# A change to a kernel

A Trainium2 kernel in Tile. Each change is traced through the code before it is run; then its result is given, and at the end why.

## The inputs

From the reference program:

~~~python
D_MODEL = 1024
BATCH = 1
SEQ = 512
DEPTH = 1
N_HEADS = 8
HEAD_DIM = 64
N_KV_GROUPS = 2
HEADS_PER_GROUP = N_HEADS // N_KV_GROUPS
ATTN_WIDTH = N_HEADS * HEAD_DIM
KV_WIDTH = N_KV_GROUPS * HEAD_DIM
CMP_BLOCK = 32
CMP_STRIDE = 16
CMP_HIDDEN = 128
SEL_BLOCK = 64
SEL_TOP = 16
WINDOW = 512
Q_CHUNK = 64
FORCE_BONUS = 1.0e4
NEG_INF = -1.0e30
CONV_CH = 512
CONV_WIDTH = 31
FFN_DIM = 2816
FFN_CONV_WIDTH = 3
NORM_EPS = 1e-6
IN_SIZES = (ATTN_WIDTH, KV_WIDTH, KV_WIDTH, KV_WIDTH, KV_WIDTH, KV_WIDTH, KV_WIDTH,
            3 * N_HEADS, 2 * CONV_CH, 2 * D_MODEL)
N_IN = sum(IN_SIZES)
DEPTH_2 = 2
GRID_W = 64
Q_BLOCK = 128
EPS = 1e-6
ROPE_THETA = 10000.0
A_HEADS = 8
A_KV_HEADS = 2
A_GROUPS = A_HEADS // A_KV_HEADS
A_Q = A_HEADS * HEAD_DIM
A_KV = A_KV_HEADS * HEAD_DIM
A_OUT = A_Q
B_HEADS = 8
B_NOPE = 64
B_ROPE = 32
B_V = 64
B_Q_LORA = 256
B_KV_LORA = 128
B_OUT = B_HEADS * B_V
C_HEADS = 16
C_KV_HEADS = 4
C_GROUPS = C_HEADS // C_KV_HEADS
WINDOW_2 = 128
def setup_inputs(seed=0):
    out = dict(first_inputs(seed))
    for name, value in second_inputs(seed + 1).items():
        if name != "x":
            out[name + "_2"] = value
    return out
def setup_inputs(seed=0):
    import zlib
    import numpy as np
    out = dict(_drawn_inputs(seed))
    spreads = {}
    factors = {'cmp_pe_k': 8.0,
     'cmp_pe_v': 2.926,
     'conv_dw_b': 3.756,
     'conv_ln_g': 2.813,
     'conv_ln_b': 7.92,
     'ffn_dw_b': 4.115,
     'norm_w_2': 8.0,
     'ada_b_2': 4.52,
     'a_q_norm_2': 8.0,
     'a_k_norm_2': 8.0,
     'b_q_lora_norm_2': 8.0,
     'b_kv_lora_norm_2': 8.0,
     'b_w_uq_2': 3.18,
     'b_w_uk_2': 3.374,
     'c_sink_2': 8.0,
     'final_norm_2': 2.842}
    for name, (base, spread) in spreads.items():
        noise = np.random.default_rng([zlib.crc32(name.encode()), seed]).standard_normal(out[name].shape)
        drawn = base * np.exp(spread * noise) if base else spread * noise
        out[name] = __import__('jax').numpy.asarray(drawn.astype(out[name].dtype))
    for name, factor in factors.items():
        out[name] = (out[name] * factor).astype(out[name].dtype)
    return out
~~~

## The kernel

This version passes the check below.

~~~python
from contextlib import ExitStack
import numpy as np
import concourse.bacc as bacc
import concourse.bass as bass
import concourse.tile as tile
from concourse import mybir
from concourse.bass_utils import run_bass_kernel_spmd
F32 = mybir.dt.float32
F32R = mybir.dt.float32r
I32 = mybir.dt.int32
AF = mybir.ActivationFunctionType
OP = mybir.AluOpType
AX = mybir.AxisListType
S = 512
D = 1024
KT = D // 128
FFN = 2816
FT = FFN // 128
EPS = 1e-6
BIG = 1e30
VEC = {}
for _name, _n in (("g1", 8), ("g2", 8), ("fg", 8), ("fn", 8), ("c", 8), ("nw", 16), ("adab", 48),
                  ("cw", 124), ("cb", 4), ("lng", 4), ("lnb", 4), ("fw", 132), ("fb", 44),
                  ("cqg", 2), ("ckvg", 1), ("pek", 16), ("pev", 16)):
    VEC[_name] = (sum(n for _, n in VEC.values()), _n)
NVEC = sum(n for _, n in VEC.values())
CST = []
for _part in ((("ident", 128), ("sl1", 8), ("sl2", 16), ("rowok", 1)),
              (("causal", 512), ("cmp", 128)),
              (("window", 384), ("axc", 256), ("axs", 256), ("rtc", 128), ("rts", 128))):
    _d = {}
    for _name, _n in _part:
        _d[_name] = (sum(n for _, n in _d.values()), _n)
    CST.append(_d)
NCST = [sum(n for _, n in d.values()) for d in CST]
def build(ctx, tc, I, out):
    nc = tc.nc
    PE, A, V, G = nc.tensor, nc.scalar, nc.vector, nc.gpsimd
    count = [0]
    pools = {}
    PSUM = bass.MemoryType.PSUM
    def pool(name, bufs, space=None):
        p = tc.tile_pool(name=name, bufs=bufs) if space is None else tc.tile_pool(name=name, bufs=bufs, space=space)
        pools[name] = ctx.enter_context(p)
    for name, bufs in (("k", 1), ("x", 8), ("h", 47), ("m", 8), ("p", 10), ("t", 6), ("wr", 2), ("wh", 4),
                       ("wl", 4), ("b", 2), ("r", 1), ("s", 8), ("z", 4)):
        pool(name, bufs)
    BANKS = (("pg", 2), ("ps", 2), ("pt", 3), ("po", 1))
    for name, bufs in BANKS:
        pool(name, bufs, PSUM)
    def new(p, shape=(128, 512), dt=F32, tag=None):
        count[0] += 1
        return pools[p].tile(list(shape), dt, tag=tag or p, name=f"{p}{count[0]}")
    def f(ap):
        return ap.bitcast(F32)
    cst = [new("k", (128, NCST[0]), tag="cst"), None, None]
    vec = new("k", (128, NVEC), tag="vec")
    row = new("k", (128, 144), tag="row")
    X = [new("x") for _ in range(KT)]
    nc.sync.dma_start(X[0], I["xT"][0:128, :])
    nc.sync.dma_start(vec[:, 0:8], I["vec"][:, 0:8])
    def cv(name, i=0, n=1):
        o = VEC[name][0] + i
        return vec[:, o:o + n]
    def cc(name, i=0, n=None):
        for t, d in zip(cst, CST):
            if name in d:
                o, m = d[name]
                return t[:, o + i:o + i + (m if n is None else n)]
    def load_constants(z):
        cst[z] = new("k", (128, max(NCST[1:])), tag="cstz")
        nc.sync.dma_start(cst[z][:, 0:NCST[z]], I[f"cst{z}"])
    ident = cc("ident")
    ones = new("k", (128, 128), tag="ones")
    V.memset(ones, 1.0)
    wpools = [[("t", "wh", "wl", G), ("t", "wh", "wl", V), ("wr", "wh", "wl", G)]]
    wcount = [0]
    def wload(src, kt, n, p=None):
        wcount[0] += 1
        pr, ph, pl, eng = wpools[0][wcount[0] % len(wpools[0])]
        if p:
            ph, pl = p
        raw = new(pr, (128, 512))
        hi = new(ph, (128, 512), F32R)
        lo = new(pl, (128, 512), F32R)
        z = kt * n
        nc.sync.dma_start(raw[:, :z], src.rearrange("p k n -> p (k n)"))
        A.activation(hi[:, :z], raw[:, :z], AF.Copy)
        eng.tensor_sub(lo[:, :z], raw[:, :z], f(hi[:, :z]))
        return [(hi[:, i * n:(i + 1) * n], lo[:, i * n:(i + 1) * n]) for i in range(kt)]
    def wsplit(src, kt, n, p=None):
        w = []
        step = max(1, 512 // n)
        for k in range(0, kt, step):
            w += wload(src[:, k:min(kt, k + step), :], min(kt, k + step) - k, n, p[k // step] if isinstance(p, list) else p)
        return w
    def mm3(ps, ls, rs, start=True, stop=True):
        n = len(ls)
        for i, ((lh, ll), (rh, rl)) in enumerate(zip(ls, rs)):
            PE.matmul(ps, ll, rh, start=start and i == 0, stop=False)
            PE.matmul(ps, lh, rl, start=False, stop=False)
            PE.matmul(ps, lh, rh, start=False, stop=stop and i == n - 1)
    gcount = [0]
    WIDE = [x for x in ("pg", "ps") for _ in range(dict(BANKS)[x])]
    WIDE = WIDE[::2] + WIDE[1::2]
    def gemm_bank():
        return new("pg")
    def wide_bank():
        gcount[0] += 1
        return new(WIDE[gcount[0] % len(WIDE)])
    def split(src, scale=None, lo_engine=None, shape=(128, 512), p="h"):
        hi = new(p, shape, F32R)
        lo = new(p, shape, F32R)
        if scale is None:
            A.activation(hi, src, AF.Copy)
            (lo_engine or V).tensor_sub(lo, src, f(hi))
        else:
            A.activation(hi, src, AF.Copy, scale=scale)
            V.scalar_tensor_tensor(lo, src, scale, f(hi), op0=OP.mult, op1=OP.subtract)
        return hi, lo
    def newton(x):
        n = x.shape[1]
        y = new("s", (128, 20))[:, :n]
        t = new("s", (128, 20))[:, :n]
        V.tensor_scalar(y.bitcast(I32), x.bitcast(I32), -0.5, float(0x5F3759DF), op0=OP.mult, op1=OP.add)
        for _ in range(3):
            V.tensor_mul(t, y, y)
            V.scalar_tensor_tensor(t, t, -0.5, x, op0=OP.mult, op1=OP.mult)
            V.scalar_tensor_tensor(y, t, 1.5, y, op0=OP.add, op1=OP.mult)
        return y
    def rsqrt(src, scale, eps):
        x = new("s", (128, 20))[:, :src.shape[1]]
        V.tensor_scalar(x, src, scale, eps, op0=OP.mult, op1=OP.add)
        return newton(x)
    def row_bcast(col, tag="ps"):
        ps = new(tag)
        for i in range(col.shape[1]):
            PE.matmul(ps[:, i * 128:(i + 1) * 128], col[:, i:i + 1].to_broadcast([128, 128]), ident,
                      start=True, stop=True)
        return ps
    def to_sbuf(ps, tag="R"):
        t = new("r", tag=tag)
        V.tensor_copy(t, ps)
        return t
    class Squares:
        def __init__(self, a=0, b=512):
            self.c = slice(a, b)
            self.acc = self.last = None
        def put(self, t):
            if self.acc is None:
                self.acc = t
            else:
                if self.last is not None:
                    if not self.own:
                        t0, self.acc = self.acc, new("z", (128, 542))[:, 0:512]
                        V.tensor_add(self.acc[:, self.c], t0[:, self.c], self.last[:, self.c])
                        self.own = True
                    else:
                        V.tensor_add(self.acc[:, self.c], self.acc[:, self.c], self.last[:, self.c])
                self.last = t
        own = False
        def add(self, src, scale=1.0):
            t = new("p")
            A.activation(t[:, self.c], src[:, self.c], AF.Square, scale=scale)
            self.put(t)
        def sums(self):
            st = new("ps")
            n = 0
            for i in range(self.c.start, self.c.stop, 128):
                PE.matmul(st[:, n:n + 1], self.acc[:, i:i + 128], ones[:, 0:1], start=True, stop=False)
                PE.matmul(st[:, n:n + 1], self.last[:, i:i + 128], ones[:, 0:1], start=False, stop=True)
                n += 1
            return st[:, 0:n]
    def stack_q(src, r0, scale):
        st = new("h", dt=F32R)
        o = 64 - r0
        A.activation(st[r0:r0 + 64], src[r0:r0 + 64], AF.Copy, scale=scale)
        V.scalar_tensor_tensor(st[o:o + 64], src[r0:r0 + 64], scale, f(st[r0:r0 + 64]),
                               op0=OP.mult, op1=OP.subtract)
        return st
    def stack_k(src, r0, n=512, dst=None):
        kh, kl = dst or (new("h", dt=F32R), new("h", dt=F32R))
        o = 64 - r0
        A.activation(kh[r0:r0 + 64, :n], src[r0:r0 + 64, :n], AF.Copy)
        V.tensor_sub(kl[r0:r0 + 64, :n], src[r0:r0 + 64, :n], f(kh[r0:r0 + 64, :n]))
        A.activation(kh[o:o + 64, :n], src[r0:r0 + 64, :n], AF.Copy)
        V.tensor_copy(kl[o:o + 64, :n], f(kl[r0:r0 + 64, :n]))
        return kh, kl
    def stack_v(src, heads, dst):
        s3 = src.rearrange("p (h d) -> p h d", d=64)
        A.activation(dst[:, :, 0:64], s3, AF.Copy)
        V.tensor_sub(dst[:, :, 64:128], s3, f(dst[:, :, 0:64]))
    def transpose_bank(parts):
        ps = new("pt")
        n = 0
        for src, o in parts:
            PE.transpose(ps[:, o:o + 128], src, ident)
            n = max(n, o + 128)
        hi = new("t", dt=F32R)
        lo = new("t", dt=F32R)
        A.activation(hi[:, :n], ps[:, :n], AF.Copy)
        V.tensor_sub(lo[:, :n], ps[:, :n], f(hi[:, :n]))
        return hi, lo
    def pv(o, v, pt, a, b, pa, start, stop):
        for z, t in enumerate(pt):
            PE.matmul(o[:, a:b], v, t[:, pa:pa + b - a], start=start and z == 0, stop=stop and z == 1)
    def o_half(o, head, dst):
        r0 = 64 * (head % 2)
        z = 64 - r0
        t = new("t")
        A.activation(t[r0:r0 + 64], o[z:z + 64], AF.Copy)
        V.tensor_add(dst[r0:r0 + 64], o[r0:r0 + 64], t[r0:r0 + 64])
    xg = []
    w0 = []
    for k in range(KT):
        if k:
            nc.sync.dma_start(X[k], I["xT"][k * 128:(k + 1) * 128, :])
        hi = new("h", dt=F32R)
        lo = new("h", dt=F32R)
        A.activation(hi, X[k], AF.Copy, scale=cv("g1", k))
        V.scalar_tensor_tensor(lo, X[k], cv("g1", k), f(hi), op0=OP.mult, op1=OP.subtract)
        xg.append((hi, lo))
        if k in (0, 2, 4, 6):
            w0 += wload(I["w_q"][k // 4][:, 2 * k % 8:2 * k % 8 + 4, :], 4, 128, ("m", "m"))
    pkv = []
    for b in range(2):
        pkv.append(gemm_bank())
        mm3(pkv[b], w0[8 * b:8 * b + 8], xg)
    total = Squares()
    for k in range(KT):
        total.add(X[k])
    nc.sync.dma_start(cst[0], I["cst0"])
    r1 = rsqrt(total.sums(), 1.0 / D, EPS)
    R1 = to_sbuf(row_bcast(r1, "pt"))
    def gemm(src, xs, kt=KT, bank=gemm_bank):
        w = wsplit(src, kt, 128)
        ps = bank()
        mm3(ps, w, xs)
        return ps
    def windows(ps, pe):
        t = new("p")
        V.tensor_mul(t, ps, R1)
        th, tl = split(t, p="p")
        Z = []
        for z in range(2):
            zh = new("h", (128, 8, 64), F32R)
            zl = new("h", (128, 8, 64), F32R)
            pz = pe[:, 8 * z:8 * z + 8]
            A.activation(zh[:, :, 63], pz, AF.Copy)
            V.tensor_sub(zl[:, :, 63], pz, f(zh[:, :, 63]))
            for zz, ss in ((zh, th), (zl, tl)):
                V.tensor_scalar(zz[:, :, 31], pz, 0.0, None, op0=OP.mult)
                for g in range(2):
                    for o in range(2):
                        dst = zz[64 * o:64 * o + 64, :, g * 32:g * 32 + 31]
                        src = f(ss[64 * g:64 * g + 64, 16 * o:16 * o + 496]).rearrange("p (n r) -> p r n", r=16)
                        src = src[:, 8 * z:8 * z + 8, :]
                        if zz is zh:
                            V.tensor_copy(dst, src)
                        else:
                            A.activation(dst, src, AF.Copy)
            Z += [(zh[:, r, :], zl[:, r, :]) for r in range(8)]
        return Z
    def compressed(Z, w1):
        hp = gemm_bank()
        for r in range(0, 16, 2):
            wcount[0] += 1
            pr, p, _, eng = wpools[0][wcount[0] % len(wpools[0])]
            raw = new(pr, (128, 2, 128))
            w = new(("wh", "wl")[r // 2 % 2], (128, 2, 256), F32R)
            nc.sync.dma_start(raw, w1[:, r:r + 2, :])
            A.activation(w[:, :, 0:128], raw, AF.Copy)
            eng.tensor_sub(w[:, :, 128:256], raw, f(w[:, :, 0:128]))
            for i in range(2):
                for z in range(2):
                    PE.matmul(hp[0:64, 0:256], Z[r + i][z], w[:, i, :], start=r + i + z == 0, stop=r + i + z == 16)
        t = new("p")
        A.activation(t[0:64, 0:256], hp[0:64, 0:256], AF.Copy)
        hp = gemm_bank()[:, 0:64]
        for z in range(2):
            PE.matmul(hp, t[0:64, z * 128:(z + 1) * 128], ident[0:64, 0:64], start=z == 0, stop=z == 1)
        pc = new("s", (128, 1))
        V.tensor_copy(pc, hp[:, 63:64])
        hid = new("p", (128, 64))
        A.activation(hid, hp, AF.Gelu_apprx_tanh, bias=pc)
        V.memset(hid[:, 31:32], 0.0)
        V.memset(hid[:, 63:64], 0.0)
        hh, hl = split(hid, shape=(128, 64), p="p")
        return hh, hl
    KB = []
    wk = [wsplit(I["w_q"][2 + b], KT, 128) for b in range(2)]
    wv = wsplit(I["w_v"], KT, 280, ("m", "h"))
    nc.sync.dma_start(vec[:, 8:NVEC], I["vec"][:, 8:NVEC])
    w2r = new("z", (128, 542))[:, 0:128]
    nc.sync.dma_start(w2r[:, 0:64], I["cmp_k_w2"])
    nc.sync.dma_start(w2r[:, 64:128], I["cmp_v_w2"])
    w2h, w2l = split(w2r, shape=(128, 128), p="z")
    w2k, w2v = [(w2h[:, i:i + 64], w2l[:, i:i + 64]) for i in (0, 64)]
    ZK = windows(pkv[0], cv("pek", 0, 16))
    ZV = windows(pkv[1], cv("pev", 0, 16))
    for b in range(2):
        ps = new("ps")
        mm3(ps, wk[b], xg)
        t = new("p")
        V.tensor_mul(t, ps, R1)
        KB.append([stack_k(t, 0), stack_k(t, 64)])
    def natural(w, xs, n, i, bank=gemm_bank):
        ps = bank()
        mm3(ps[:, 0:n], [(xh[:, i * 128:(i + 1) * 128], xl[:, i * 128:(i + 1) * 128]) for xh, xl in xs], w)
        return ps
    load_constants(1)
    nc.sync.dma_start(row, I["row"])
    VB = []
    GN = new("k", (128, 4, 24), tag="gates")
    for i in range(4):
        ps = natural(wv, xg, 280, i)
        t = new("p")
        A.activation(t[:, 0:280], ps[:, 0:280], AF.Copy, scale=r1[:, i:i + 1])
        vt = new("h", (128, 4, 128), F32R)
        stack_v(t[:, 0:256], 4, vt)
        VB.append(vt)
        A.activation(GN[:, i, :], t[:, 256:280], AF.Sigmoid)
    zs, conv = [], []
    def conv_input(c):
        pa = gemm(I["w_u"][2 * c], xg)
        ta = new("p")
        V.tensor_mul(ta, pa, R1)
        pgt = gemm(I["w_u"][2 * c + 1], xg)
        tg = new("p")
        V.tensor_mul(tg, pgt, R1)
        A.activation(tg, tg, AF.Sigmoid)
        z = new("z", (128, 542))
        V.memset(z[:, 0:30], 0.0)
        G.tensor_mul(z[:, 30:542], ta, tg)
        zs.append(z)
        y = new("h")
        A.activation(y, z[:, 0:512], AF.Identity, bias=cv("cb", c), scale=cv("cw", c * 31))
        conv.append(y)
    def query_pair(m):
        ps = gemm(I["w_q"][4 + m], xg)
        t = new("p")
        V.tensor_mul(t, ps, R1)
        return [stack_q(t, 0, 0.125), stack_q(t, 64, 0.125)]
    def group_compressed(g, q):
        bias = new("b")
        b4 = bias.rearrange("p (i h n) -> p i h n", i=4, h=4)
        for i in range(4):
            G.tensor_tensor(b4[:, i], cc("cmp", i * 32, 32).unsqueeze(1).to_broadcast([128, 4, 32]),
                            cc("sl1", 4 * g, 4).unsqueeze(2).to_broadcast([128, 4, 32]), op=OP.mult)
        p = new("p")[:, 0:512]
        p3 = p.rearrange("p (a n) -> p a n", n=32)
        for y in range(2):
            ps = new("ps")
            for i in range(2):
                for h in range(4):
                    o = i * 256 + h * 64
                    PE.matmul(ps[:, o:o + 64], q[h][:, (2 * y + i) * 128:(2 * y + i + 1) * 128], KC[:, g],
                              start=True, stop=True)
            s4 = ps.rearrange("p (a z n) -> p a z n", z=2, n=32)
            pa = p3[:, 8 * y:8 * y + 8]
            V.tensor_tensor(pa, s4[:, :, 0], bias.rearrange("p (a n) -> p a n", n=32)[:, 8 * y:8 * y + 8], op=OP.add)
            V.tensor_tensor(pa, pa, s4[:, :, 1], op=OP.add)
        mx = new("s", (128, 16))
        sm = new("s", (128, 16))
        V.tensor_reduce(out=mx, in_=p3, op=OP.max, axis=AX.X)
        V.tensor_tensor(p3, p3, mx.unsqueeze(2).to_broadcast([128, 16, 32]), op=OP.subtract)
        A.activation(p, p, AF.Exp)
        V.tensor_reduce(out=sm, in_=p3, op=OP.add, axis=AX.X)
        V.reciprocal(sm, sm)
        s3 = sm.rearrange("p (i h) -> p i h", i=4)
        V.tensor_tensor(s3, s3, GN[:, :, 12 * g:12 * g + 12:3], op=OP.mult)
        V.tensor_scalar(sm[:, 0:4], sm[:, 0:4], cc("rowok"), None, op0=OP.mult)
        G.tensor_tensor(p3, p3, sm.unsqueeze(2).to_broadcast([128, 16, 32]), op=OP.mult)
        ct = new("pt")
        for i in range(4):
            PE.transpose(ct[:, i * 128:(i + 1) * 128], p[:, i * 128:(i + 1) * 128], ident)
        return split(ct)
    QG = [query_pair(0)]
    hk = compressed(ZK, I["cmp_k_w1"])
    kp = gemm_bank()
    mm3(kp[0:64, 0:64], [w2k], [hk])
    KC = new("k", (128, 2, 2, 32), F32R, "kc")
    k3 = kp[0:64, 0:64].rearrange("p (g n) -> p g n", g=2)
    A.activation(KC[0:64, :, 0], k3, AF.Copy)
    V.tensor_sub(KC[0:64, :, 1], k3, f(KC[0:64, :, 0]))
    V.tensor_copy(KC[64:128], f(KC[0:64]))
    QG[0] += query_pair(1)
    hv = compressed(ZV, I["cmp_v_w1"])
    VC = []
    for g in range(2):
        vp = gemm_bank()
        mm3(vp[0:32, 0:64], [(hv[0][:, g * 32:g * 32 + 32], hv[1][:, g * 32:g * 32 + 32])], [w2v])
        vt = new("k", (128, 1, 128), F32R, tag=f"vc{g}")
        stack_v(vp[0:32, 0:64], 1, vt[0:32])
        for q in range(1, 4):
            V.tensor_copy(vt[32 * q:32 * q + 32], f(vt[0:32]))
        VC.append(vt)
    conv_input(0)
    def b1_scores(h, b, q, bias):
        g = h // 4
        u = [new("p"), new("p"), new("p")]
        P = [u[0][:, 0:128], u[1][:, 0:256], u[0][:, 128:512], u[2][:, 0:512]]
        for i in range(4):
            w = (i + 1) * 128
            ps = new("ps")
            for z in range(2):
                PE.matmul(ps[:, :w], q[:, i * 128:(i + 1) * 128], KB[b][g][z][:, :w], start=z == 0, stop=z == 1)
            nm = new("s", (128, 2))
            sm = new("s", (128, 2))
            p = P[i]
            V.tensor_tensor_reduce(out=p, in0=ps[:, :w], in1=bias[:, (3 - i) * 128:512], op0=OP.add, op1=OP.min,
                                   scale=-1.0, scalar=3e38, accum_out=nm[:, 0:1])
            A.activation(p, p, AF.Exp, bias=nm[:, 0:1], scale=-1.0, accum_out=sm[:, 0:1])
            V.reciprocal(sm[:, 1:2], sm[:, 0:1])
            V.tensor_mul(sm[:, 1:2], sm[:, 1:2], GN[:, i, h * 3 + 1 + b:h * 3 + 2 + b])
            G.tensor_scalar(p, p, sm[:, 1:2], 0.0, op0=OP.mult, op1=OP.add)
        return P
    def b1_values(h, b, P, o, pct, dst):
        v = 2 * b + h // 4
        pt = transpose_bank([(P[i][:, 0:128], i * 128) for i in range(4)])
        pv(o, VB[0][:, v, :], pt, 0, 512, 0, b == 0, False)
        pt = transpose_bank([(P[i][:, 128:256], (i - 1) * 128) for i in range(1, 4)] + [(P[3][:, 384:512], 384)])
        pv(o, VB[1][:, v, :], pt, 128, 512, 0, False, False)
        pv(o, VB[3][:, v, :], pt, 384, 512, 384, False, False)
        pt = transpose_bank([(P[i][:, 256:384], (i - 2) * 128) for i in (2, 3)])
        pv(o, VB[2][:, v, :], pt, 256, 512, 0, False, False)
        if b == 1:
            j = 32 * (h % 4)
            for z in range(2):
                PE.matmul(o, VC[h // 4][j:j + 32, 0, :], pct[z][j:j + 32, :], start=False, stop=z == 1)
            o_half(o, h, dst)
    wpools[0] = [("wr", "wh", "wl", G)]
    OF = []
    prev = None
    for h in range(8):
        if h in (1, 3, 5):
            conv_input((h + 1) // 2)
        if h == 2:
            QG.append(query_pair(2) + query_pair(3))
        if h % 4 == 0:
            qs = QG[h // 4]
            pct = group_compressed(h // 4, qs)
        bias = new("b")
        G.tensor_scalar(bias, cc("causal"), cc("sl1", h, 1), 0.0, op0=OP.mult, op1=OP.add)
        if h % 2 == 0:
            OF.append(new("h"))
        for b in range(2):
            P = b1_scores(h, b, qs[h % 4], bias)
            if prev:
                if prev[1] == 0:
                    o = new("po")
                b1_values(prev[0], prev[1], prev[2], o, prev[3], OF[prev[0] // 2])
            prev = (h, b, P, pct)
    b1_values(prev[0], prev[1], prev[2], o, prev[3], OF[3])
    OS = [split(t, lo_engine=G) for t in OF]
    def merge_gates(m):
        gts = []
        for b in range(2):
            ps = gemm(I["w_g"][2 * m + b], xg)
            t = new("m" if m < 4 else "h")
            V.tensor_mul(t, ps, R1)
            gts.append(t)
        return gts
    GM = []
    for m in range(7):
        GM.append(merge_gates(m))
        for t in range(1 + 30 * m // 7, 1 + 30 * (m + 1) // 7):
            for c in range(4):
                V.scalar_tensor_tensor(conv[c], zs[c][:, t:t + 512], cv("cw", c * 31 + t), conv[c],
                                       op0=OP.mult, op1=OP.add)
    total = Squares()
    for c in range(4):
        total.put(conv[c])
    mp = new("ps")
    PE.matmul(mp, ones, total.acc, start=True, stop=False)
    PE.matmul(mp, ones, total.last, start=False, stop=True)
    total = Squares()
    for c in range(4):
        V.scalar_tensor_tensor(conv[c], mp, -1.0 / 512, conv[c], op0=OP.mult, op1=OP.add)
        total.add(conv[c])
    GM += [merge_gates(m) for m in range(7, 8)]
    RV = to_sbuf(row_bcast(rsqrt(total.sums(), 1.0 / 512, EPS)), "R'")
    ZS = []
    for c in range(4):
        V.tensor_mul(conv[c], conv[c], RV)
        A.activation(conv[c], conv[c], AF.Silu, scale=cv("lng", c), bias=cv("lnb", c))
        ZS.append(split(conv[c]))
    MG = []
    for m in range(KT):
        gts = GM[m]
        w = wsplit(I["w_br"][m], 8, 128)
        for b, src in enumerate((OS, ZS)):
            A.activation(gts[b], gts[b], AF.Sigmoid)
            ps = wide_bank()
            mm3(ps, w[4 * b:4 * b + 4], src)
            V.tensor_mul(gts[b], ps, gts[b])
        V.tensor_add(gts[0], gts[0], gts[1])
        MG.append(split(gts[0]))
    wpools[0] = [("wr", "wh", "wl", G), ("t", "m", "m", G)]
    HG = []
    total = Squares()
    for m in range(KT):
        ps = gemm(I["w_o"][m], MG, bank=wide_bank)
        V.tensor_add(X[m], X[m], ps)
        HG.append(split(X[m], cv("g2", m)))
        total.add(X[m])
    R2 = to_sbuf(row_bcast(rsqrt(total.sums(), 1.0 / D, EPS), "po"), "R'")
    ca = new("k", (128, 8), tag="ca")
    A.activation(ca, cv("c", 0, 8), AF.Silu)
    MD = [new("k", (128, 24), tag=f"md{l}") for l in range(2)]
    mods = [(l, n) for l in range(2) for n in range(6)]
    pending = []
    def modulation():
        if mods:
            l, n = mods.pop(0)
            acc = new("z", (128, 542))[:, 0:512]
            for k in range(KT):
                raw = new("b") if k % 2 else new("z", (128, 542))[:, 0:512]
                nc.sync.dma_start(raw, I["ada_w"][l, k * 128:(k + 1) * 128, n * 512:(n + 1) * 512])
                if k == 0:
                    V.tensor_scalar(acc, raw, ca[:, 0:1], None, op0=OP.mult)
                else:
                    V.scalar_tensor_tensor(acc, raw, ca[:, k:k + 1], acc, op0=OP.mult, op1=OP.add)
            pending.append((l, n, acc))
    def modulation_sums():
        if pending:
            l, n, acc = pending.pop(0)
            mp = new("po")
            for c in range(4):
                PE.matmul(mp[:, c:c + 1], acc[:, c * 128:(c + 1) * 128], ones[:, 0:1], start=True, stop=True)
            V.tensor_add(MD[l][:, 4 * n:4 * n + 4], mp[:, 0:4], cv("adab", 24 * l + 4 * n, 4))
    def up(j):
        cs = []
        for b in range(2):
            m = 2 * j + b
            ps = gemm(I["w_up"][m], HG, bank=wide_bank)
            u = new("p", (128, 514))
            V.memset(u[:, 0:2], 0.0)
            V.tensor_mul(u[:, 2:514], ps, R2)
            t = new("p")
            A.activation(t, u[:, 0:512], AF.Identity, scale=cv("fw", 3 * m), bias=cv("fb", m))
            for i in (1, 2):
                V.scalar_tensor_tensor(t, u[:, i:i + 512], cv("fw", 3 * m + i), t, op0=OP.mult, op1=OP.add)
            cs.append(t)
        A.activation(cs[0], cs[0], AF.Silu)
        G.tensor_mul(cs[0], cs[0], cs[1])
        ACTV.append(split(cs[0]))
    wpools[0] = [("wr", "wh", "wl", G), ("t", "m", "m", G)]
    ACTV = []
    AHEAD = 2
    for j in range(11 + AHEAD):
        up(j)
        modulation_sums()
        if j in (1, 4, 7, 10):
            modulation()
    for m in range(KT):
        ps = gemm(I["w_dn"][m][:, 0:11, :], ACTV, 11, wide_bank)
        V.tensor_add(X[m], X[m], ps)
        modulation_sums()
        if m % 2:
            modulation()
    for j in range(11 + AHEAD, FT):
        up(j)
        modulation_sums()
        if j in (14, 17, 20):
            modulation()
    wpools[0] = [("wr", "wh", "wl", G), ("t", "wh", "wl", G)]
    for m in range(KT):
        ps = gemm(I["w_dn"][m][:, 11:18, :], ACTV[11:], 7, wide_bank)
        V.tensor_add(X[m], X[m], ps)
        modulation_sums()
        if m == 1:
            modulation()
    def by_halves(src, k0, k1, xs, evac, raw):
        ws = []
        wpools[0] = [(raw, "h", "h", G), (raw, "h", "h", V)]
        for th in range(2):
            c = slice(256 * th, 256 * th + 256)
            for m in range(KT):
                if th == 0:
                    ws.append(wsplit(src[m][:, k0:k1, :], k1 - k0, 128))
                ps = wide_bank()
                mm3(ps[:, 0:256], ws[m], [(a[:, c], b[:, c]) for a, b in xs])
                evac(th, m, ps[:, 0:256], c)
            wpools[0] = [("wr", "wh", "wl", G)]
            yield th, c
    def modulated(k, gain, shift, R, c):
        t = new("p")
        V.scalar_tensor_tensor(t[:, c], X[k][:, c], gain, R, op0=OP.mult, op1=OP.mult)
        if c.start == 0:
            H[k] = (new("h", dt=F32R), new("h", dt=F32R))
        hi, lo = H[k]
        A.activation(hi[:, c], t[:, c], AF.Identity, bias=shift)
        V.scalar_tensor_tensor(lo[:, c], t[:, c], shift, f(hi[:, c]), op0=OP.add, op1=OP.subtract)
    MOD = []
    for l in range(2):
        gn = new("k", (128, 8), tag=f"gnw{l}")
        V.scalar_tensor_tensor(gn, MD[l][:, 8:16], 1.0, cv("nw", 8 * l, 8), op0=OP.add, op1=OP.mult)
        MOD.append((MD[l], gn))
    md, gn = MOD[0]
    fgn = new("k", (128, 8), tag="fgn")
    V.tensor_mul(fgn, gn, cv("fg", 0, 8))
    H = [None] * KT
    sums = [[Squares(256 * th, 256 * th + 256) for _ in range(2)] for th in range(2)]
    def down(th, m, ps, c):
        V.tensor_add(X[m][:, c], X[m][:, c], ps)
        sums[th][0].add(X[m])
        sums[th][1].add(X[m], cv("fg", m))
    xr = []
    for th, c in by_halves(I["w_dn"], 18, 22, ACTV[18:], down, "t"):
        v = new("s", (128, 16))[:, 0:4]
        t = new("s", (128, 16))[:, 0:2]
        V.tensor_scalar(v[:, 0:2], sums[th][0].sums(), 1.0 / D, EPS, op0=OP.mult, op1=OP.add)
        V.tensor_scalar(t, v[:, 0:2], EPS, None, op0=OP.mult)
        V.scalar_tensor_tensor(v[:, 2:4], sums[th][1].sums(), 1.0 / D, t, op0=OP.mult, op1=OP.add)
        R = row_bcast(newton(v), "pt")
        for k in range(KT):
            modulated(k, fgn[:, k:k + 1], md[:, k:k + 1], R[:, 256:512], c)
        r0 = new("r", tag=("R", "R'")[th])
        A.activation(r0[:, c], R[:, 0:256], AF.Copy)
        xr.append((r0, c))
        if th == 0:
            wpools[0] = [("t", "wh", "wl", G), ("wr", "wh", "wl", V)]
            wkv = wsplit(I["w_kv"], KT, 256, ("m", "m"))
            wqa = wsplit(I["w_qa"], KT, 512, [("h", "h")] * 2 + [("z", "z")] + [("h", "h")] * 5)
    load_constants(2)
    tabs = []
    for name, go in (("q", 0), ("k", 64)):
        for tname in ("axc", "axs"):
            if tname == "axc":
                tab = new("b", (128, 2, 4, 64))
            t = tab[:, 0 if tname == "axc" else 1]
            G.tensor_tensor(t, cc(tname).rearrange("p (i d) -> p i d", d=64),
                            row[:, go:go + 64].unsqueeze(1).to_broadcast([128, 4, 64]), op=OP.mult)
            tabs.append(t)
    tqc, tqs, tkc, tks = tabs
    def rope(dst, src, ctab, stab, heads, d, nb):
        cs = new("p")[:, 0:heads * d].rearrange("p (h d) -> p h d", d=d)
        sn = new("p")[:, 0:heads * d].rearrange("p (h d) -> p h d", d=d)
        V.tensor_tensor(cs, src, ctab.unsqueeze(1).to_broadcast([128, heads, d]), op=OP.mult)
        V.tensor_tensor(sn, src, stab.unsqueeze(1).to_broadcast([128, heads, d]), op=OP.mult)
        d5, c5, s5 = [t.rearrange("p h (b z d) -> p (h b) z d", b=nb, z=2) for t in (dst, cs, sn)]
        for z in range(2):
            V.tensor_tensor(d5[:, :, z], c5[:, :, z], s5[:, :, 1 - z], op=OP.add)
    KNT = new("h", (128, 4, 2, 64))
    VA, QN, KN, CN, KR = [], [], [], [], []
    ss = new("s", (128, 40), tag="ss")
    def key_values(i):
        ps = natural(wkv, H, 256, i, wide_bank)
        vt = new("h", (128, 2, 128), F32R)
        stack_v(ps[:, 128:256], 2, vt)
        VA.append(vt)
        t = new("p")
        A.activation(t[:, 0:128], ps[:, 0:128], AF.Square, scale=0.125)
        V.tensor_reduce(out=ss[:, 10 * i + 8:10 * i + 10], in_=t[:, 0:128].rearrange("p (h d) -> p h d", d=64),
                        op=OP.add, axis=AX.X)
        kn = KNT[:, i]
        rope(kn, ps[:, 0:128].rearrange("p (h d) -> p h d", d=64), tkc[:, i, :], tks[:, i, :], 2, 64, 2)
        KN.append(kn)
    def queries(i):
        ps = natural(wqa, H, 512, i, wide_bank)
        t = new("p")
        A.activation(t, ps, AF.Square, scale=0.125)
        V.tensor_reduce(out=ss[:, 10 * i:10 * i + 8], in_=t.rearrange("p (h d) -> p h d", d=64), op=OP.add, axis=AX.X)
        qn = new("h")
        rope(qn.rearrange("p (h d) -> p h d", d=64), ps.rearrange("p (h d) -> p h d", d=64), tqc[:, i, :],
             tqs[:, i, :], 8, 64, 2)
        QN.append(qn)
    for i in range(4):
        if i % 2 == 0:
            key_values(i)
            key_values(i + 1)
        queries(i)
        if i % 2:
            rs = rsqrt(ss[:, 10 * i - 10:10 * i + 10], 1.0, EPS)
            for z in range(2):
                r = rs[:, 10 * z:10 * z + 10].unsqueeze(2)
                k3 = KN[i - 1 + z]
                V.tensor_tensor(k3, k3, r[:, 8:10].to_broadcast([128, 2, 64]), op=OP.mult)
                q3 = QN[i - 1 + z].rearrange("p (h d) -> p h d", d=64)
                V.tensor_tensor(q3, q3, r[:, 0:8].to_broadcast([128, 8, 64]), op=OP.mult)
    def latent_inputs(w, i):
        ps = natural(w, H, 416, i)
        t = new("p")
        ss = new("s", (128, 16))
        A.activation(t[:, 0:256], ps[:, 0:256], AF.Square, scale=1.0 / 16, accum_out=ss[:, 0:1])
        A.activation(t[:, 256:384], ps[:, 256:384], AF.Square, scale=128 ** -0.5, accum_out=ss[:, 1:2])
        rc = rsqrt(ss[:, 0:2], 1.0, EPS)
        cn = new("h")
        A.activation(cn[:, 0:256], ps[:, 0:256], AF.Copy, scale=rc[:, 0:1])
        A.activation(cn[:, 256:384], ps[:, 256:384], AF.Copy, scale=rc[:, 1:2])
        rope(cn[:, 384:416].unsqueeze(1), ps[:, 384:416].unsqueeze(1), cc("rtc", i * 32, 32), cc("rts", i * 32, 32),
             1, 32, 1)
        CN.append(cn)
    for r0, c in xr:
        for k in range(KT):
            G.tensor_mul(X[k][:, c], X[k][:, c], r0[:, c])
            G.tensor_scalar(X[k][:, c], X[k][:, c], cv("fg", k), 0.0, op0=OP.mult, op1=OP.add)
    wc = wsplit(I["w_c"], KT, 416, [("m", "m")] * 4 + [("h", "h")] * 3 + [("wh", "wl")])
    for i in range(4):
        latent_inputs(wc, i)
    def transposed(srcs, m=128, p="pt"):
        ps = new(p)
        for i, s in enumerate(srcs):
            PE.transpose(ps[0:m, i * 128:(i + 1) * 128], s, ident)
        return ps
    ps = transposed([kn.rearrange("p h d -> p (h d)") for kn in KN])
    KA = [stack_k(ps, 0), stack_k(ps, 64)]
    QS = []
    for m in range(4):
        ps = transposed([qn[:, m * 128:(m + 1) * 128] for qn in QN])
        QS += [stack_q(ps, 0, 0.125), stack_q(ps, 64, 0.125)]
    def dense_scores(qk):
        P = []
        for i in range(4):
            ps = new("ps")
            for z, (q, k) in enumerate(qk):
                PE.matmul(ps, q[:, i * 128:(i + 1) * 128], k, start=z == 0, stop=z == len(qk) - 1)
            nm = new("s", (128, 2))
            sm = new("s", (128, 2))
            V.reduce_max(out=nm[:, 0:1], in_=ps, axis=AX.X, negate=True)
            p = new("p")
            A.activation(p, ps, AF.Exp, bias=nm[:, 0:1], scale=1.0, accum_out=sm[:, 0:1])
            V.reciprocal(sm[:, 1:2], sm[:, 0:1])
            G.tensor_scalar(p, p, sm[:, 1:2], 0.0, op0=OP.mult, op1=OP.add)
            P.append(p)
        return P
    def dense_values(h, P, vs, dst):
        o = new("po")
        for j in range(4):
            pt = transpose_bank([(P[i][:, j * 128:(j + 1) * 128], i * 128) for i in range(4)])
            pv(o, vs[j], pt, 0, 512, 0, j == 0, j == 3)
        o_half(o, h, dst)
    def gate_tile(src):
        ps = gemm(src, H)
        t = new("m")
        A.activation(t, ps, AF.Silu)
        return t
    CQ, CK, KRP, QB, VM, WK = [], [], [], {}, [], []
    def latent_operands():
        for k in range(2):
            CQ.append(split(transposed([c[:, k * 128:(k + 1) * 128] for c in CN]), cv("cqg", k)))
        CK.append(split(transposed([c[:, 256:384] for c in CN]), cv("ckvg")))
        ps = transposed([c[:, 384:416] for c in CN], 32)
        KRP.extend([new("h", dt=F32R), new("h", dt=F32R)])
        A.activation(KRP[0][64:96], ps[0:32], AF.Copy)
        V.tensor_sub(KRP[1][64:96], ps[0:32], f(KRP[0][64:96]))
    def latent_queries(z):
        w = wsplit(I["w_uq"][z], 2, 384)
        for i in range(4):
            ps = gemm_bank()
            mm3(ps[:, 0:384], [(qh[:, i * 128:(i + 1) * 128], ql[:, i * 128:(i + 1) * 128]) for qh, ql in CQ], w)
            p3 = ps[:, 0:384].rearrange("p (h d) -> p h d", d=96)
            t = new("h", (128, 4, 96))
            A.activation(t[:, :, 0:64], p3[:, :, 0:64], AF.Copy)
            rope(t[:, :, 64:96], p3[:, :, 64:96], cc("rtc", i * 32, 32), cc("rts", i * 32, 32), 4, 32, 1)
            QB[z, i] = t
    def latent_values():
        w = wsplit(I["w_uv"], 1, 512)
        ch, cl = CK[0]
        for i in range(4):
            ps = gemm_bank()
            mm3(ps, [(ch[:, i * 128:(i + 1) * 128], cl[:, i * 128:(i + 1) * 128])], w)
            vs = []
            for z in range(2):
                vt = new("h", (128, 4, 128), F32R)
                stack_v(ps[:, z * 256:(z + 1) * 256], 4, vt)
                vs.append(vt)
            VM.append(vs)
        WK.append(wsplit(I["w_uk"], 1, 512)[0])
    GT = [None] * 8
    OC = []
    def dense_output(h, P, vs):
        if h % 2 == 0:
            OC.append(new("z", (128, 542))[:, 0:512])
        dst = OC[-1]
        dense_values(h, P, vs, dst)
        if h % 2:
            G.tensor_mul(dst, dst, GT[(h + 8 * (len(OC) > 4)) // 2])
            OC[-1] = split(dst, lo_engine=G)
    sc = 96 ** -0.5
    kpair = []
    def latent_scores(h):
        if h % 2 == 0:
            ps = gemm_bank()
            o = (h // 2) * 128
            mm3(ps, [(WK[0][0][:, o:o + 128], WK[0][1][:, o:o + 128])], CK)
            for r0 in (0, 64):
                kh = new("h", dt=F32R)
                kl = new("h", dt=F32R)
                A.activation(kh[0:64], ps[r0:r0 + 64], AF.Copy)
                V.tensor_sub(kl[0:64], ps[r0:r0 + 64], f(kh[0:64]))
                V.tensor_copy(kh[64:96], f(KRP[0][64:96]))
                V.tensor_copy(kl[64:96], f(KRP[1][64:96]))
                kpair.append((kh, kl))
        kh, kl = kpair.pop(0)
        ps = transposed([QB[h // 4, i][:, h % 4, :] for i in range(4)], 96)
        qh = new("h", dt=F32R)
        ql = new("h", dt=F32R)
        A.activation(qh[0:96], ps[0:96], AF.Copy, scale=sc)
        V.scalar_tensor_tensor(ql[0:96], ps[0:96], sc, f(qh[0:96]), op0=OP.mult, op1=OP.subtract)
        return dense_scores([(ql[0:96], kh[0:96]), (qh[0:96], kl[0:96]), (qh[0:96], kh[0:96])])
    def first_half(src, m):
        ps = gemm(src[m][:, 0:4, :], OC[0:4], 4)
        V.scalar_tensor_tensor(X[m], ps, md[:, 16 + m:17 + m], X[m], op0=OP.mult, op1=OP.add)
    def extra(todo):
        for x in todo.split():
            if x[0] == "g":
                GT[int(x[1])] = gate_tile(I["w_gt"][int(x[1])])
            elif x == "O":
                latent_operands()
            elif x[0] == "Q":
                latent_queries(int(x[1]))
            elif x == "V":
                latent_values()
    P = dense_scores([(QS[0], KA[0][0]), (QS[0], KA[0][1])])
    for h, todo in enumerate(("g0 g1", "g2", "g3 O", "g4", "Q0", "V", "g5", "g6")):
        g2 = (h + 1) // 4
        Pn = dense_scores([(QS[h + 1], KA[g2][0]), (QS[h + 1], KA[g2][1])]) if h < 7 else latent_scores(0)
        extra(todo)
        dense_output(h, P, [v[:, h // 4, :] for v in VA])
        P = Pn
    for h in range(8):
        Pn = latent_scores(h + 1) if h < 7 else None
        dense_output(h, P, [v[h // 4][:, h % 4, :] for v in VM])
        P = Pn
        extra(("g7", "Q1", "", "", "", "", "", "")[h])
        first_half(I["w_eo"], h)
    sums = [Squares(0, 256), Squares(256, 512)]
    def attn_out(th, m, ps, c):
        V.scalar_tensor_tensor(X[m][:, c], ps, md[:, 16 + m:17 + m], X[m][:, c], op0=OP.mult, op1=OP.add)
        sums[th].add(X[m])
    H = [None] * KT
    for th, c in by_halves(I["w_eo"], 4, 8, OC[4:], attn_out, "m"):
        R = row_bcast(rsqrt(sums[th].sums(), 1.0 / D, EPS), "pt")
        for k in range(KT):
            modulated(k, MOD[1][1][:, k:k + 1], MOD[1][0][:, k:k + 1], R[:, 0:256], c)
    md = MOD[1][0]
    VO = []
    wov = wsplit(I["w_ov"], KT, 256, ("m", "m"))
    for i in range(4):
        ps = natural(wov, H, 256, i, wide_bank)
        vt = new("h", (128, 4, 128), F32R)
        stack_v(ps[:, 0:256], 4, vt)
        VO.append(vt)
    KO = []
    for m in range(2):
        ps = gemm(I["w_ok"][m], H)
        KO += [stack_k(ps, 0), stack_k(ps, 64)]
    qpair = []
    def window_scores(h):
        if h % 2 == 0:
            ps = gemm(I["w_oq"][h // 2], H)
            qpair.extend([stack_q(ps, 0, 0.125), stack_q(ps, 64, 0.125)])
        q = qpair.pop(0)
        kv = KO[h // 4]
        bias = new("b")
        G.tensor_scalar(bias[:, 0:384], cc("window"), cc("sl2", h, 1), 0.0, op0=OP.mult, op1=OP.add)
        nm = new("s", (128, 4), tag="wnm")
        sm = new("s", (128, 4), tag="wsm")
        sk = new("s", (128, 4), tag="wsk")
        u = [new("p"), new("p"), new("p")]
        P = [u[0][:, 0:256], u[1][:, 0:384], u[2][:, 0:384], u[0][:, 256:512]]
        for i in range(4):
            a, b = max(0, i - 1) * 128, min(4, i + 2) * 128
            w = b - a
            ps = new("ps")
            for z in range(2):
                PE.matmul(ps[:, :w], q[:, i * 128:(i + 1) * 128], kv[z][:, a:b], start=z == 0, stop=z == 1)
            o = 128 if i == 0 else 0
            p = P[i]
            V.tensor_tensor_reduce(out=p, in0=ps[:, :w], in1=bias[:, o:o + w], op0=OP.add, op1=OP.min,
                                   scale=-1.0, scalar=3e38, accum_out=nm[:, i:i + 1])
            V.tensor_scalar(nm[:, i:i + 1], nm[:, i:i + 1], nsink[:, h:h + 1], None, op0=OP.min)
            A.activation(p, p, AF.Exp, bias=nm[:, i:i + 1], scale=-1.0, accum_out=sm[:, i:i + 1])
        A.activation(sk, nm, AF.Exp, bias=row[:, 128 + h:129 + h], scale=1.0)
        V.tensor_add(sm, sm, sk)
        V.reciprocal(sm, sm)
        for i in range(4):
            G.tensor_scalar(P[i], P[i], sm[:, i:i + 1], 0.0, op0=OP.mult, op1=OP.add)
        return P
    def window_values(h, P, dst):
        o = new("po")
        def blk(i, j):
            c = (j - max(0, i - 1)) * 128
            return P[i][:, c:c + 128]
        def v(j):
            return VO[j][:, h // 4, :]
        pt = transpose_bank([(blk(0, 0), 0), (blk(1, 0), 128), (blk(2, 3), 256), (blk(3, 3), 384)])
        pv(o, v(0), pt, 0, 256, 0, True, False)
        pv(o, v(3), pt, 256, 512, 256, False, False)
        pt = transpose_bank([(blk(i, 1), i * 128) for i in range(3)])
        pv(o, v(1), pt, 0, 384, 0, False, False)
        pt = transpose_bank([(blk(i, 2), (i - 1) * 128) for i in range(1, 4)])
        pv(o, v(2), pt, 128, 512, 0, False, True)
        o_half(o, h, dst)
    nsink = new("k", (128, 16), tag="nsink")
    V.tensor_scalar(nsink, row[:, 128:144], -1.0, None, op0=OP.mult)
    OC = []
    P = window_scores(0)
    for h in range(16):
        Pn = window_scores(h + 1) if h < 15 else None
        if h % 2 == 0:
            dst = new("z", (128, 542))[:, 0:512]
            gt = gate_tile(I["w_og"][h // 2])
        window_values(h, P, dst)
        if h % 2:
            G.tensor_mul(dst, dst, gt)
            OC.append(split(dst, lo_engine=G))
        P = Pn
        if h >= 8:
            first_half(I["w_oo"], h - 8)
    sums = [Squares(0, 256), Squares(256, 512)]
    for th, c in by_halves(I["w_oo"], 4, 8, OC[4:], attn_out, "m"):
        R = row_bcast(rsqrt(sums[th].sums(), 1.0 / D, EPS), "pt")
        for m in range(KT):
            V.scalar_tensor_tensor(X[m][:, c], X[m][:, c], cv("fn", m), R[:, 0:256], op0=OP.mult, op1=OP.mult)
            nc.sync.dma_start(out[m * 128:(m + 1) * 128, c], X[m][:, c])
def _cols(v):
    return v.reshape(-1, 128).T
def _kxn(w):
    k, n = w.shape
    return w.reshape(k // 128, 128, n).transpose(1, 0, 2)
def _mtiles(w):
    k, n = w.shape
    return w.reshape(k // 128, 128, n // 128, 128).transpose(2, 1, 0, 3)
def _constants():
    c = {}
    p = np.arange(128)
    c["ident"] = np.eye(128)
    c["sl1"] = np.tile(2.0 ** (-8.0 * np.arange(1, 9) / 8), (128, 1))
    c["sl2"] = np.tile(2.0 ** (-8.0 * np.arange(1, 17) / 16), (128, 1))
    dist = 384 + p[:, None] - np.arange(512)[None, :]
    c["causal"] = np.where(dist >= 0, -dist, -BIG)
    rel = np.arange(384)[None, :] - 128 - p[:, None]
    c["window"] = np.where(np.abs(rel) <= 128, -np.abs(rel), -BIG)
    t = np.arange(4)[None, :, None] * 128 + p[:, None, None]
    n = np.arange(32)[None, None, :]
    dist = t - (16 * n + 31)
    c["cmp"] = np.where((dist >= 0) & (n < 31), -dist, -BIG).reshape(128, 128)
    c["rowok"] = (p >= 31)[:, None]
    tok = np.arange(4)[None, :] * 128 + p[:, None]
    inv = np.float32(10000.0) ** (-np.arange(0, 32, 2, dtype=np.float32) / np.float32(32))
    def table(pos):
        ang = pos.astype(np.float32)[:, :, None] * inv.astype(np.float32)
        return np.cos(ang), np.sin(ang)
    cr, sr = table(tok // 64)
    co, so = table(tok % 64)
    ct, st = table(tok)
    c["axc"] = np.concatenate([cr, cr, co, co], -1).reshape(128, 256)
    c["axs"] = np.concatenate([sr, -sr, so, -so], -1).reshape(128, 256)
    c["rtc"] = np.concatenate([ct, ct], -1).reshape(128, 128)
    c["rts"] = np.concatenate([st, -st], -1).reshape(128, 128)
    return [np.concatenate([np.asarray(c[k], np.float32) for k in d], 1) for d in CST]
def _arrays(a):
    w = a["w_in"][0]
    q, kc, vc, ks, vs, kw, vw, gn, ua, ug, ga, gb = np.split(
        w, [512, 640, 768, 896, 1024, 1152, 1280, 1304, 1816, 2328, 3352], axis=1)
    r = {}
    def weave(x, y):
        x, y = _mtiles(x), _mtiles(y)
        return np.stack([x, y], 1).reshape((-1,) + x.shape[1:])
    r["xT"] = a["x"][0].T
    r["w_u"] = weave(ua, ug)
    r["w_q"] = _mtiles(np.concatenate([kc, vc, ks, kw, q], 1))
    r["w_v"] = _kxn(np.concatenate([vs, vw, gn], 1))
    r["w_g"] = weave(ga, gb)
    for n in "kv":
        w1 = a[f"cmp_{n}_w1"][0].reshape(2, 16, 64, 128)
        r[f"cmp_{n}_w1"] = w1.transpose(0, 2, 1, 3).reshape(128, 16, 128)
        r[f"cmp_{n}_w2"] = a[f"cmp_{n}_w2"][0]
    r["w_br"] = np.concatenate([_mtiles(a["w_attn_br"][0]), _mtiles(a["w_conv_br"][0])], 2)
    r["w_o"] = _mtiles(a["w_out"][0])
    up = a["ffn_w_up"][0]
    r["w_up"] = weave(up[:, :FFN], up[:, FFN:])
    r["w_dn"] = _mtiles(a["ffn_w_down"][0])
    r["ada_w"] = a["ada_w_2"]
    e = a["even_w_in_2"][0]
    qa, ka, va, gga, cq, ckv, kr, ggb = np.split(e, [512, 640, 768, 1280, 1536, 1664, 1696], axis=1)
    r["w_kv"] = _kxn(np.concatenate([ka, va], 1))
    r["w_c"] = _kxn(np.concatenate([cq, ckv, kr], 1))
    r["w_qa"] = _kxn(qa)
    r["w_gt"] = _mtiles(np.concatenate([gga, ggb], 1))
    uq = a["b_w_uq_2"][0]
    r["w_uq"] = np.stack([_kxn(uq[:, :384]), _kxn(uq[:, 384:])])
    r["w_uk"] = a["b_w_uk_2"][0].reshape(128, 1, 512)
    r["w_uv"] = a["b_w_uv_2"][0].reshape(128, 1, 512)
    r["w_eo"] = _mtiles(a["even_w_out_2"][0])
    o = a["odd_w_in_2"][0]
    r["w_oq"] = _mtiles(o[:, :1024])
    r["w_ok"] = _mtiles(o[:, 1024:1280])
    r["w_ov"] = _kxn(o[:, 1280:1536])
    r["w_og"] = _mtiles(o[:, 1536:])
    r["w_oo"] = _mtiles(a["odd_w_out_2"][0])
    def woven(x):
        x = x.reshape(2, FT, 128, -1)
        return x.transpose(2, 1, 0, 3).reshape(128, -1)
    def pe(x):
        return x.reshape(2, 16, 64).transpose(0, 2, 1).reshape(128, 16)
    v = {
        "g1": _cols(a["norm1_g"][0]), "g2": _cols(a["norm2_g"][0]), "fg": _cols(a["final_g"]),
        "fn": _cols(a["final_norm_2"]), "c": _cols(a["c_2"][0]),
        "nw": np.concatenate([_cols(x) for x in a["norm_w_2"]], 1),
        "adab": np.concatenate([_cols(x) for x in a["ada_b_2"]], 1),
        "cw": a["conv_dw_w"][0].T.reshape(4, 128, 31).transpose(1, 0, 2).reshape(128, 124),
        "cb": _cols(a["conv_dw_b"][0]), "lng": _cols(a["conv_ln_g"][0]), "lnb": _cols(a["conv_ln_b"][0]),
        "fw": woven(a["ffn_dw_w"][0].T), "fb": woven(a["ffn_dw_b"][0]),
        "cqg": _cols(a["b_q_lora_norm_2"][0]), "ckvg": _cols(a["b_kv_lora_norm_2"][0]),
        "pek": pe(a["cmp_pe_k"][0]), "pev": pe(a["cmp_pe_v"][0]),
    }
    r["vec"] = np.concatenate([v[k] for k in VEC], 1)
    rows = np.concatenate([a["a_q_norm_2"][0], a["a_k_norm_2"][0], a["c_sink_2"][0]])
    r["row"] = np.broadcast_to(rows[None, :], (128, 144))
    for z, x in enumerate(_constants()):
        r[f"cst{z}"] = x
    return {k: np.ascontiguousarray(x) for k, x in r.items()}
def kernel(**inputs):
    arrays = _arrays({k: np.asarray(v) for k, v in inputs.items()})
    nc = bacc.Bacc("TRN2", target_bir_lowering=False, num_devices=1)
    I = {}
    for name, x in arrays.items():
        I[name] = nc.dram_tensor(name, x.shape, mybir.dt.from_np(x.dtype), kind="ExternalInput").ap()
    out = nc.dram_tensor("out", (D, S), F32, kind="ExternalOutput").ap()
    with tile.TileContext(nc) as tc, ExitStack() as ctx:
        build(ctx, tc, I, out)
    r = run_bass_kernel_spmd(nc, [arrays], core_ids=[0])
    return np.ascontiguousarray(r.results[0]["out"].T)[None]
~~~

## The check

Each version is built for the chip and then run in the instruction-level simulator with its race detector on. The run must end, and the outputs must be finite and agree with the reference within bounds. A version can fail by a data race, a semaphore race, a deadlock, NaN or inf, wrong values, a read of memory that it has not written, or a refusal by the build. The simulator fills memory that was never written with NaN and refuses most reads of bytes that still belong to an earlier tile. Tile gives a tile its slot at its first write; tiles of one tag take their slots in the order in which the code first writes them, while other ready work may be reordered; a deadlock over slots is found when the kernel is built. The race detector takes semaphore waits and drains, with what follows from them, as order. Queue order serves between TensorE's matmuls and transposes, except in the row-tile case below; on another engine it does not order a compute instruction's write after an earlier compute instruction's read, whatever the distance. It also counts as data races, when nothing orders them, two engines on one PSUM bank and 32-partition quadrant, reads included; two matmuls from different row tiles of one tiling mode into one bank and quadrant; and two Pool instructions in which different Q7 cores both read or both write the same 16 partitions, the cores being counted from each operand's start partition. A wait on an engine's compute instruction covers its earlier compute instructions. Most reads of SBUF or PSUM bytes last written under another tensor's name are refused, padding included.

## Change 1, to the kernel above

~~~diff
--- before.py
+++ after.py
@@ -42,7 +42,7 @@
     def pool(name, bufs, space=None):
         p = tc.tile_pool(name=name, bufs=bufs) if space is None else tc.tile_pool(name=name, bufs=bufs, space=space)
         pools[name] = ctx.enter_context(p)
-    for name, bufs in (("k", 1), ("x", 8), ("h", 47), ("m", 8), ("p", 10), ("t", 6), ("wr", 2), ("wh", 4),
+    for name, bufs in (("k", 1), ("x", 8), ("h", 45), ("m", 8), ("p", 11), ("t", 6), ("wr", 3), ("wh", 4),
                        ("wl", 4), ("b", 2), ("r", 1), ("s", 8), ("z", 4)):
         pool(name, bufs)
     BANKS = (("pg", 2), ("ps", 2), ("pt", 3), ("po", 1))
~~~

### Trace

1. The diff has one hunk, the SBUF pool table. `("h", 47)` becomes 45, `("p", 10)` becomes 11 and `("wr", 2)` becomes 3. No shape, index, semaphore, PSUM bank or instruction changes; only the slot counts of tags h, p and wr do.

2. Is there space? The growth is tiny but the total is near the limit, so bytes per partition are added with 32-byte padding. k: 640+1824+576+4608+512+384+512+1024+32+192+64+32+64 = 10464. x 16384, h 45·2048 = 92160, m 16384, p 11·2080 = 22880 (its largest tile is `(128, 514)`), t 12288, wr 6144, wh 8192, wl 8192, b 4096, r with two tags 4096. s: 8·96+8·160+3·8·32 = 2816. z 4·2176 = 8704. Sum: 212800. The Trainium skill's SBUF page gives about 208 KiB usable, 212992. It fits narrowly, with 32 bytes more in use than before.

3. More p and wr slots only relax waits. The question is whether 45 h slots can close a cycle. Live h tiles are counted in code order.

4. First phase: xg 16, the lo halves from `wsplit(I["w_v"], KT, 280, ("m", "h"))` 8, ZK and ZV 8, KB 8, VB 4. At VB i=3 that is 44, which is within 45. Head loop: after wv and the Z tiles go, h=0 has 36, h=2 and h=3 have 40; at h=4 QG[0] and KB[.][0] are gone. Fine.

5. Merge phase: 16 xg, 8 OS, 4 conv and 8 gates make 36; MG stays near 34. FFN: HG 16 plus `11 + AHEAD` = 13 pairs make 42. The second part has 16+22 = 38.

6. `by_halves(I["w_dn"], 18, 22, ...)`: ACTV 8, ws 16 and H 16 make 40. wqa then asks for 7 pairs, a total of 54, already above 47. With 45, loads 0 and 1 take four slots, load 2 takes its z pair, and load 3's hi takes the fifth; its lo blocks. Does half th=1 need anything behind it? Its matmuls read ws, H is already placed, and its Squares need p and two z slots (2+2 of 4). No t, wr or new h is needed. It runs, frees 24, and wqa continues.

7. Attention A: H 16, wqa 14, KNT 1, VA 4 and QN 4 make 39; at QS m=3, H16+VA4+CN4+KA4+QS8+QN4 = 40. `latent_operands` at h=2 reaches 40 with KA[0] gone.

8. h=5, `latent_values`: H16, VA4, CQ4, CK2, KRP2, QB4, KA[1] 2, QS[7] 1, OC 4 make 39. VM adds 8, giving 47. So 45 stops at VM i=3. What frees a slot without a new h? `dense_scores` for head 7 uses ps banks, p and s. P5 and P6 hold 8 of 11 p slots, and P5 drains through `dense_values` of head 5, which needs only t, pt, po and z. Scores(7) then frees QS[7] and KA[1], 3 slots, leaving 36+8 = 44.

9. The head-5 `split(dst, lo_engine=G)` then wants 46, so its lo blocks at 45. Can H die first? The last reader of H is g7, `gate_tile(I["w_gt"][int(x[1])])`. It needs wr, wh, wl, one pg bank and an m slot. m holds at most the 8 gates. The pg order is g5, latent_scores(0) (which may sit holding one bank while kh waits), g6, g7; the second pg bank serves the last two. wh/wl order puts g7 before Q1 and before `first_half`. None of these waits on the blocked split, so H's 16 slots come free. The 47-slot version needed the same release: 46 live plus six for latent_scores(0) is 52, and VA's four would leave 48.

10. Afterwards: the latent loop stays below 40. The w_eo halves have OC 8, ws 16 and H 16, so 40. The window loop has at most H16+VO4+KO2+q1+OC14 = 37 at h=13. The w_oo halves stay near 24.

11. Data hazards: no access changed, and slot reuse is ordered by the tile releases, so a race or stale read has no new source. Arithmetic and operand legality are untouched.

12. Weighing: the riskiest point is the blocked VM and OC split of steps 8 and 9. It is closed by scores(7) and by g7's gemm, neither of which takes an h slot. The thin space margin is second. The forecast is a pass, with deadlock as the main alternative.

Verdict before the run: it passes the check (chance of passing: 77 in 100).

### Result

The version passed the check.

## Why change 1 passed

A near version deadlocked:

~~~text
DeadlockException: Deadlock detected!
Tile m92_355 (needed by I-358, InstActivation from kernel.py::88) is waiting for a slot of tag 'm' of pool 'm' (bufs=7); all of that tag's slots are held by m71_313, m74_319, m77_325, m80_331, m83_337, m86_343, m89_349.
Tile z435_1764 (needed by I-1765, InstMemset from kernel.py::333) is waiting for a slot of tag 'z' of pool 'z' (bufs=4); all of that tag's slots are held by z225_1015, z294_1269, z95_364, z96_365.
Tile b296_1274 (needed by I-1275, InstTensorScalarPtr from kernel.py::444) is waiting for a slot of tag 'b' of pool 'b' (bufs=2); all of that tag's slots are held by b227_1020, b236_1067.
[cut]
~~~

From that version to this one:

~~~diff
--- before.py
+++ after.py
@@ -43,5 +43,5 @@
         p = tc.tile_pool(name=name, bufs=bufs) if space is None else tc.tile_pool(name=name, bufs=bufs, space=space)
         pools[name] = ctx.enter_context(p)
-    for name, bufs in (("k", 1), ("x", 8), ("h", 47), ("m", 7), ("p", 11), ("t", 6), ("wr", 2), ("wh", 4),
+    for name, bufs in (("k", 1), ("x", 8), ("h", 45), ("m", 8), ("p", 11), ("t", 6), ("wr", 3), ("wh", 4),
                        ("wl", 4), ("b", 2), ("r", 1), ("s", 8), ("z", 4)):
         pool(name, bufs)
~~~

Tile gives a slot at the first write, so a tag needs as many slots as it has tiles that must be live together. That rule follows from what the check states of Tile and from the message.

The near version shows the limit on `m`. `wsplit(I["w_v"], KT, 280, ("m", "h"))` has `step = max(1, 512 // n)` = 1, so it makes eight loads, each with its hi tile in `m`. `natural(wv, xg, 280, i)` reads all eight in each of four accumulations, so the first is free only after the accumulation for i=3, which needs the eighth. With `("m", 7)` the seven holders, m71_313 to m89_349, go up by three names per load (raw, hi, lo), and m92_355 is the eighth hi. The z and b waits are likely downstream. This version's `("m", 8)` holds all eight.

What change 1 lowers is `h`. In this phase 16 xg, 8 wv lo, 8 Z, 8 KB and 4 VB tiles make 44, one under 45. Later demand exceeds 45 in wqa and around VM, but the blocked tiles wait only for work that needs no new `h` slot: the th=1 half, then head 7's scores and the g7 gemm.

Space is 212800 bytes against about 212992.

On a chip. No chip run of this version is shown, and a pass in the simulator leaves that open.

The trace in hindsight. Steps 8 and 9 decided it: 39 live plus VM's 8 is 47, head 7's scores free 3, leaving 44, and the head-5 split then wants 46; g7 lets H's 16 go. Step 4's 44 and step 6's 54 also recount correctly.

The result settles the doubts about deadlock over `h` and the thin space margin. The trace did not count the eight `m` tiles of wv, the limit the near version hit; change 1 leaves `m` at 8. Step 7 left out the six `h` tiles of `wc`: with wqa still live they make 39+6 = 45, and the next tile, cn, can wait for wqa's release.

To carry over. When slots move between tags of a Tile pool table, count for each tag the tiles that one repeated accumulation reads together, and for each demand above the count find the release and check that it needs no new slot of that tag.
